# Two-layer network of FFNs and three-branch attention mixers, split float32r matmuls

A Trainium2 kernel in Tile, and a series of changes to it. Each change is traced through the code, then its result is given.

Weights stream by DMA into `raw` tiles. ACT rounds each to a float32r high part and DVE subtracts to get the low part, so a product is formed from three float32r terms on PE. `unit`, `fill` and `tick` interleave this splitting with generator tasks that drain PSUM banks, while `tc.manual_schedule()` is in force. `duo` runs K=64 halves of matmuls on two row tiles of the PE array into different banks, then swaps the banks. A Pool `memset` on `dot` waits for both tiles' first runs, and the second runs wait for that `memset`. In `wide_out` the order of `P` and `Q` alternates with `u`, so that a bank begins each call on the row tile that wrote it last.

## The inputs

The reference program's inputs, by name, type and shape:

~~~text
x: float32 [1, 256, 1024]
ffn1_norm: float32 [2, 1024]
ffn1_w1: float32 [2, 1024, 2816]
ffn1_w3: float32 [2, 1024, 2816]
ffn1_w2: float32 [2, 2816, 1024]
mix_norm: float32 [2, 1024]
w_in: float32 [2, 1024, 6752]
na_q_norm: float32 [2, 64]
na_k_norm: float32 [2, 64]
na_rpb: float32 [2, 8, 15, 31]
gla_gf_up: float32 [2, 16, 256]
gla_gf_bias: float32 [2, 256]
gla_gb_up: float32 [2, 16, 256]
gla_gb_bias: float32 [2, 256]
gla_out_norm: float32 [2, 128]
mla_cq_norm: float32 [2, 256]
mla_ckv_norm: float32 [2, 256]
mla_w_uq: float32 [2, 256, 768]
mla_w_ukv: float32 [2, 256, 1024]
mla_q_norm: float32 [2, 192]
mla_k_norm: float32 [2, 192]
w_br_na: float32 [2, 512, 1024]
w_br_gla: float32 [2, 512, 1024]
w_br_mla: float32 [2, 512, 1024]
w_out: float32 [2, 1024, 1024]
ffn2_norm: float32 [2, 1024]
ffn2_w1: float32 [2, 1024, 2816]
ffn2_w3: float32 [2, 1024, 2816]
ffn2_w2: float32 [2, 2816, 1024]
~~~

## The kernel

This version passes the check below. Parts that the changes do not touch are left out, as marked.

~~~python
import numpy as np
import concourse.bass as bass
import concourse.tile as tile
from concourse import mybir
F32 = mybir.dt.float32
F32R = mybir.dt.float32r
BF = mybir.dt.bfloat16
I32 = mybir.dt.int32
AF = mybir.ActivationFunctionType
ALU = mybir.AluOpType
AX = mybir.AxisListType
DEPTH = 2
D = 1024
SEQ = 256
DFF = 2816
NCH = DFF // 256
NB = DFF // 128
EPS = 1e-6
GATE0 = 416
GATEN = 408
SPLIT_AHEAD = 2
RAW_BUFS = 3
HL_BUFS = 4
S2_BUFS = 31
ROW = {}
# ... lines 26 to 29 left out
ROWN = _o
COL = {"naq": 0, "nak": 1, "gf": 2, "gb": 4}
COLN = 6
class Task:
    def __init__(self, gen, wait):
        self.gen, self.wait, self.done = gen, wait, False
def body(tc, T):
# ... lines 37 to 39 left out
    with ctx:
        ctx.enter_context(tc.manual_schedule())
        cst = ctx.enter_context(tc.tile_pool(name="cst", bufs=1))
        wp = ctx.enter_context(tc.tile_pool(name="wp", bufs=1))
        sp = ctx.enter_context(tc.tile_pool(name="sp", bufs=1))
        sm = ctx.enter_context(tc.tile_pool(name="sm", bufs=1))
        pp = ctx.enter_context(tc.tile_pool(name="pp", bufs=1, space=bass.MemoryType.PSUM))
        PE, ACT, DVE, POOL = nc.tensor, nc.scalar, nc.vector, nc.gpsimd
        def s2(shape=(128, 512), dt=F32):
            return sp.tile(list(shape), dt, name="s2", tag="s2", bufs=S2_BUFS)
        def small(n, dt=F32, tag="sm", bufs=24):
            return sm.tile([128, n], dt, name=tag, tag=tag, bufs=bufs)
        def bank(tag, bufs):
            return pp.tile([128, 512], F32, name=tag, tag=tag, bufs=bufs)
# ... lines 54 to 57 left out
        for l in range(DEPTH):
            W = T["layers"][l]
# ... lines 60 to 63 left out
            def add(nm):
                for kh in range(2):
                    units.append((W["in_" + nm][kh], 2048))
# ... lines 67 to 71 left out
            add("nq")
            units.append((W["ukv"], 2048))
            add("gv")
            add("nk")
            for j in range(2):
                units.append((W["in_qk"][j], 2048))
            for g in range(4):
                for kh in range(2):
                    units.append((W["in_g"][g, kh], 4 * GATEN))
            for h in range(2):
                for kh in range(2):
                    units.append((W["in_late"][h, kh], 2048))
            for b in ("na", "mla", "gla"):
                for h in range(2):
                    units.append((W["br_" + b][h], 2048))
            for u in range(4):
                units.append((W["out"][u], 2048))
            for c in range(NB):
                units.append((W["f2_w13"][c], 2048))
            for u in range(NCH):
                units.append((W["f2_w2"][u], 2048))
        NU = len(units)
        raws, hls = {}, {}
        st = {"dma": 0, "hi": 0, "lo": 0, "next": 0}
        def dma_to(i):
            while st["dma"] <= min(i, NU - 1):
                j = st["dma"]
                ap, F = units[j]
                r = wp.tile([128, 2048], F32, name="raw", tag="raw", bufs=RAW_BUFS)
                if j == 0:
                    for q in range(4):
                        nc.sync.dma_start(out=r[:, q * 512:q * 512 + 512], in_=ap[:, q * 512:q * 512 + 512])
                else:
                    nc.sync.dma_start(out=r[:, :F], in_=ap)
                raws[j] = r
                st["dma"] += 1
        def half(p):
            j, h = divmod(p, 2)
            F = units[j][1]
            return j, h, slice(h * F // 2, (h + 1) * F // 2)
        def emit_hi():
            j, h, sl = half(st["hi"])
            dma_to(j)
            if h == 0:
                hls[j] = wp.tile([128, 2, 2048], F32R, name="hl", tag="hl", bufs=HL_BUFS)
            ACT.activation(out=hls[j][:, 0, sl], in_=raws[j][:, sl], func=AF.Copy)
            st["hi"] += 1
        def emit_lo():
            j, h, sl = half(st["lo"])
            hl, r = hls[j], raws[j]
            DVE.tensor_tensor(out=hl[:, 1, sl], in0=r[:, sl], in1=hl[:, 0, sl].bitcast(F32), op=ALU.subtract)
            st["lo"] += 1
            if h == 1:
                del raws[j]
                dma_to(j + RAW_BUFS)
        def split_to(n):
            n = min(n, 2 * NU)
            while st["lo"] < n:
                if st["hi"] == st["lo"]:
                    emit_hi()
                emit_lo()
        def unit():
            i = st["next"]
            st["next"] += 1
            split_to(2 * i + 3)
            return hls[i]
        def fill():
            lim = 2 * min(st["next"] + SPLIT_AHEAD, NU)
            while st["lo"] < st["hi"]:
                emit_lo()
            for _ in range(2 if st["hi"] < lim - 1 else 1):
                if st["hi"] < lim:
                    emit_hi()
        tasks = []
        def step(tk):
            try:
                tk.wait = next(tk.gen) or 1
            except StopIteration:
                tk.done = True
                tasks.remove(tk)
        def tick(fill_last=False):
            if not fill_last:
                fill()
            for tk in list(tasks):
                if tk.done:
                    continue
                tk.wait -= 1
                if tk.wait <= 0:
                    step(tk)
            if fill_last:
                fill()
        def spawn(gen, wait=1):
            tk = Task(gen, wait)
            tasks.append(tk)
            return tk
        def finish(tk):
            while not tk.done:
                step(tk)
        x = cst.tile([128, 2, D], F32, name="x")
        idt = cst.tile([128, 128], F32, name="idt")
        xT = cst.tile([128, 2, 2, 8, 128], F32R, name="xT")
        gates = cst.tile([128, 2, 2048], F32, name="gates")
        rope = cst.tile([128, 2, 2, 64], F32, name="rope")
        am = cst.tile([128, 64], I32, name="am")
        aT = [cst.tile([128, 2, 2, 128], F32, name=f"aT{t}") for t in range(2)]
        gcol = cst.tile([128, 8], F32, name="gcol")
        mhalf = cst.tile([128, 16], F32, name="mhalf")
        ones = cst.tile([128, 1], F32, name="ones")
        zT = cst.tile([32, 2, 256], F32R, name="zT")
        def load_consts():
            nc.sync.dma_start(out=rope, in_=T["rope"])
            nc.sync.dma_start(out=am, in_=T["am"])
            for t in range(2):
                POOL.memset(aT[t], 0.0)
        def load_gain(ap):
            g = small(8, tag="gain", bufs=2)
            nc.sync.dma_start(out=g, in_=ap)
            return g
        params = {}
        def load_params(l):
            W = T["layers"][l]
            row = sp.tile([128, ROWN], F32, name="row", tag="row", bufs=1)
            nc.sync.dma_start(out=row, in_=W["row"].partition_broadcast(128))
            col = sp.tile([128, COLN], F32, name="col", tag="col", bufs=2)
            nc.sync.dma_start(out=col, in_=W["col"])
            gup = sp.tile([32, 512], F32, name="gup", tag="gup", bufs=1)
            nc.sync.dma_start(out=gup, in_=W["gup"])
            params[l] = (row, col, gup)
        def junk(n):
            return sp.tile([128, 512], BF, name="junk", tag="junk", bufs=1)[:, :n]
        def split_bank(ps, hi, lo, n=512):
            ACT.activation(out=hi, in_=ps, func=AF.Copy)
            DVE.tensor_tensor(out=lo, in0=ps, in1=hi.bitcast(F32), op=ALU.subtract)
        rs_x = {}
        rs_sq, rs_b, ss_x = {}, {}, {}
        def xdst(t, h):
            return [xT[:, t, w, 4 * h:4 * h + 4, :].rearrange("p k n -> p (k n)") for w in range(2)]
        def norm_task(t, h, G):
            sl = slice(h * 512, h * 512 + 512)
# ... lines 211 to 216 left out
            for k in range(4):
                kk = 4 * h + k
                ACT.activation(out=xT[:, t, 0, kk, :], in_=ps[:, k * 128:(k + 1) * 128], func=AF.Copy,
                               scale=G[:, kk:kk + 1])
            for k in range(4):
                kk = 4 * h + k
                DVE.scalar_tensor_tensor(out=xT[:, t, 1, kk, :], in0=ps[:, k * 128:(k + 1) * 128],
                                         scalar=G[:, kk:kk + 1], in1=xT[:, t, 0, kk, :].bitcast(F32),
                                         op0=ALU.mult, op1=ALU.subtract)
            ACT.activation(out=junk(512), in_=x[:, t, sl], func=AF.Square, accum_out=ss_x[t][:, h:h + 1])
            if h == 1:
                rs_tk[t] = spawn(rs_task(t))
        rs_tk = {}
        def rs_task(t):
            ss = ss_x[t]
            DVE.tensor_tensor(out=ss[:, 0:1], in0=ss[:, 0:1], in1=ss[:, 1:2], op=ALU.add)
            r = rs_x[t] = small(1)
            DVE.tensor_scalar(ss[:, 1:2], ss[:, 0:1], 1.0 / D, EPS, op0=ALU.mult, op1=ALU.add)
            POOL.tensor_tensor(out=r, in0=ss[:, 1:2], in1=mhalf[:, 0:1], op=ALU.pow)
            yield 1
            for count in (64, 256):
                q = rs_sq[t, count] = small(1)
                DVE.tensor_scalar(q, r, r, 1.0 / count, op0=ALU.mult, op1=ALU.mult)
        def rs_ready():
            for t in range(2):
                finish(rs_tk[t])
        def rs_bcast():
            rs_ready()
            ps = tr_t()
            for t in range(2):
                PE.transpose(ps[:, t * 128:t * 128 + 128], rs_x[t].to_broadcast([128, 128]), idt)
            o = rs_b["x"] = sp.tile([128, 256], F32, name="rsb", tag="rsb", bufs=1)
            ACT.activation(out=o, in_=ps[:, :256], func=AF.Copy)
        def start_first():
            POOL.memset(mhalf, -0.5)
            POOL.memset(ones, 1.0)
            ACT.activation(out=junk(1), in_=ones, func=AF.Copy)
            nc.scalar.dma_start(out=gcol, in_=T["gcol"])
            nc.gpsimd.dma_start(out=idt, in_=T["ident"])
            xr = [s2((128, 2, 256)) for _ in range(4)]
            for j in range(2):
                raws[j] = wp.tile([128, 2048], F32, name="raw", tag="raw", bufs=RAW_BUFS)
            for q in range(4):
                sl = slice(q * 512, q * 512 + 512)
                nc.sync.dma_start(out=xr[q], in_=T["xT"][:, 2 * q:2 * q + 2, :])
                nc.sync.dma_start(out=raws[0][:, sl], in_=units[0][0][:, sl])
            for p in range(2):
# ... lines 264 to 266 left out
            hl = hls[0] = wp.tile([128, 2, 2048], F32R, name="hl", tag="hl", bufs=HL_BUFS)
# ... lines 268 to 271 left out
            def part(acc, hl, ks, b):
                o = acc[b][:, :256].rearrange("p (t n) -> p t n", t=2)
                for k in ks:
                    a = k * 256 + b * 128
                    mm(o, hl[:, 0, a:a + 128], xT[:, :, 0, k, :], k == 0, False)
                    mm(o, hl[:, 0, a:a + 128], xT[:, :, 1, k, :], False, False)
                    mm(o, hl[:, 1, a:a + 128], xT[:, :, 0, k, :], False, k == 7)
            accs = [[at_t(), at_t()], [acc_t(), acc_t()]]
            raw0 = raws[0]
            for q in range(4):
                sl = slice(q * 512, q * 512 + 512)
                ks = (2 * q, 2 * q + 1)
                for k in ks:
                    ACT.activation(out=xT[:, :, 0, k, :], in_=xr[q][:, k % 2, :].rearrange("p (t n) -> p t n", t=2),
                                   func=AF.Copy, scale=gcol[:, k:k + 1])
                ACT.activation(out=hl[:, 0, sl], in_=raw0[:, sl], func=AF.Copy)
                for k in ks:
                    DVE.scalar_tensor_tensor(out=xT[:, :, 1, k, :],
                                             in0=xr[q][:, k % 2, :].rearrange("p (t n) -> p t n", t=2),
                                             scalar=gcol[:, k:k + 1], in1=xT[:, :, 0, k, :].bitcast(F32),
                                             op0=ALU.mult, op1=ALU.subtract)
                DVE.tensor_tensor(out=hl[:, 1, sl], in0=raw0[:, sl], in1=hl[:, 0, sl].bitcast(F32), op=ALU.subtract)
                for b in range(2):
                    part(accs[0], hl, ks, b)
            st["next"] = 2
            for p in range(2):
                split_to(3 + p)
                for b in range(2):
                    part(accs[1], hls[1], range(4 * p, 4 * p + 4), b)
                if p == 0:
                    split_to(4)
            split_to(6)
            for t in range(2):
                ss_x[t] = small(2)
                for h in range(2):
                    ACT.activation(out=junk(512), in_=x[:, t, h * 512:h * 512 + 512], func=AF.Square,
                                   accum_out=ss_x[t][:, h:h + 1])
            for t in range(2):
                rs_tk[t] = run(rs_task(t))
                step(rs_tk[t])
            return accs
        def X(hl, k, t):
            return xT[:, t, hl, k, :]
        def mm(out, lhsT, rhs, start, stop):
            return PE.matmul(out=out, lhsT=lhsT, rhs=rhs, start=start, stop=stop, skip_group_check=True).ins
        HALF = (slice(0, 64), slice(64, 128))
        dot = cst.tile([1, 4], F32, name="dot")
        SYNC = mybir.DependencyInfo(mybir.DependencyClass.Sync, mybir.DependencyReason.DATA)
        def duo(P, Q, between=None):
            gate = {}
            for second in (False, True):
                for n, pair in enumerate(zip(*((Q, P) if second else (P, Q)))):
                    last = [None, None]
                    for i in range(len(pair[0][0])):
                        for r in range(2):
                            ops, start, stop = pair[r]
                            out, lhsT, rhs = ops[i]
                            last[r] = mm(out, lhsT[HALF[r]], rhs[HALF[r]], start and not second and i == 0,
                                         stop and second and i == len(ops) - 1)
                            if second and i == 0:
                                tc.add_manual_dep(last[r], gate[n], SYNC, reason="the other row tile's run in this bank")
                    if not second:
                        g = POOL.memset(dot[:, n:n + 1], 0.0).ins
                        for r in range(2):
                            tc.add_manual_dep(g, last[r].name, SYNC, reason="both row tiles' runs")
                        gate[n] = g.name
                    if between is not None and not (second and n == len(P) - 1):
                        between()
        def burst(acc, lh, hl, ks, t, N, start, stop, k0=0):
            n = len(ks)
            for i, k in enumerate(ks):
                a, b = (i + k0) * N, (i + k0 + 1) * N
                mm(acc, lh(0, k, t), hl[:, 0, a:b], start and i == 0, False)
                mm(acc, lh(0, k, t), hl[:, 1, a:b], False, False)
                mm(acc, lh(1, k, t), hl[:, 0, a:b], False, stop and i == n - 1)
        def run(g):
            return spawn(g)
        def drain(f, t, acc):
            g = f(t, acc)
            if g is None:
                return None
            return run(g)
        def dense8(N, evac, pre=None, between=None):
            tks = []
            if pre is not None:
                ua, ub = unit(), unit()
                for t in range(2):
                    for h in range(2):
                        finish(pre[t, h])
                    acc = acc_t()
                    burst(acc[:, :N], X, ua, range(4), t, N, True, False)
                    tick(t == 0)
                    burst(acc[:, :N], X, ub, range(4, 8), t, N, False, True)
                    tks.append(drain(evac, t, acc))
                    tick()
                return tks
            accs = [acc_t(), acc_t()]
            for kh in range(2):
                u = unit()
                for t in range(2):
                    if kh == 0 and between:
                        between(t)
                    burst(accs[t][:, :N], X, u, range(4 * kh, 4 * kh + 4), t, N, kh == 0, kh == 1)
                    if kh:
                        tks.append(drain(evac, t, accs[t]))
                    tick()
            return tks
        def wide_out(first, lhs, nu, done):
            accs = {}
            hold = []
            for u in range(nu):
                hl = unit()
                if u >= nu - 2:
                    hold.append((u, hl))
                    continue
                if u == 0:
                    for t in range(2):
                        accs[t] = (acc_t(), acc_t())
                P, Q = (wide_runs(accs[t], lhs, u, hl, t) for t in range(2))
                duo(*((Q, P) if u % 2 else (P, Q)), between=tick)
                tick()
            for t in range(2):
                for h in range(2):
                    for u, hl in hold:
                        for kk in range(2):
                            a = kk * 1024 + h * 512
                            mm(accs[t][h], lhs(0, u, kk, t), hl[:, 0, a:a + 512], False, False)
                            mm(accs[t][h], lhs(0, u, kk, t), hl[:, 1, a:a + 512], False, False)
                            mm(accs[t][h], lhs(1, u, kk, t), hl[:, 0, a:a + 512], False, u == nu - 1 and kk == 1)
                    done(t, h, accs[t][h])
                    tick(True)
        def wide_runs(acc, lhs, u, hl, t):
            runs = []
            for h in range(2):
                ops = []
                for kk in range(2):
                    sl = slice(kk * 1024 + h * 512, kk * 1024 + h * 512 + 512)
                    for x_, w_ in ((0, 0), (0, 1), (1, 0)):
                        ops.append((acc[h], lhs(x_, u, kk, t), hl[:, w_, sl]))
                runs.append((ops, u == 0, False))
            return runs
        def ffn(norms, after, prefetch, first=None, out=None):
            uT = {}
            def tform(i, hl, t):
                acc = acc_t()
                burst(acc[:, :256], X, hl, range(8), t, 256, True, True)
                s = s2((128, 128))
                if not rs_tk[t].done and t not in rs_x:
                    step(rs_tk[t])
                ACT.activation(out=s, in_=acc[:, :128], func=AF.Silu, scale=rs_x[t])
                DVE.scalar_tensor_tensor(out=s, in0=acc[:, 128:256], scalar=rs_x[t], in1=s,
                                         op0=ALU.mult, op1=ALU.mult)
                return s
            def tr_task(us):
                ps = tr_t().rearrange("p (k t n) -> p k t n", k=2, t=2)
                for t in range(2):
                    for i in range(2):
                        PE.transpose(ps[:, i, t, :], us[i, t], idt)
                for i in range(2):
                    o = uT[i] = s2((128, 2, 256), F32R)
                    split_bank(ps[:, i].rearrange("p t n -> p (t n)"), o[:, 0, :], o[:, 1, :])
                return
                yield
            def fdrain(i, a, b=None):
                g = s2((128, 2, 256))
                rb = rs_b["x"]
                if b is None:
                    for j in range(2):
                        ACT.activation(out=g[:, j, :], in_=a[j][:, 256:], func=AF.Copy)
                        DVE.tensor_tensor(out=g[:, j, :], in0=a[j][:, :256], in1=g[:, j, :], op=ALU.add)
                    POOL.tensor_tensor(out=g, in0=g, in1=rb[:, None, :].to_broadcast([128, 2, 256]), op=ALU.mult)
                    yield 1
                else:
                    DVE.tensor_tensor(out=g[:, 0, :], in0=a, in1=rb, op=ALU.mult)
                    DVE.tensor_tensor(out=g[:, 1, :], in0=b, in1=rb, op=ALU.mult)
                ACT.activation(out=g[:, 0, :], in_=g[:, 0, :], func=AF.Silu)
                yield 1
                DVE.tensor_tensor(out=g[:, 0, :], in0=g[:, 0, :], in1=g[:, 1, :], op=ALU.mult)
                o = uT[i] = s2((128, 2, 256), F32R)
                ACT.activation(out=o[:, 0, :], in_=g[:, 0, :], func=AF.Copy)
                yield 1
                DVE.tensor_tensor(out=o[:, 1, :], in0=g[:, 0, :], in1=o[:, 0, :].bitcast(F32), op=ALU.subtract)
            def fform(i):
                hl = unit()
                acc = [(at_t() if i == 3 else acc_t()) for _ in range(2)]
                for b in range(2):
                    o = acc[b].rearrange("p (w t n) -> p w t n", w=2, t=2)
                    for k in range(8):
                        a = k * 256 + b * 128
                        both = xT[:, :, :, k, :].rearrange("p t w n -> p w t n")
                        mm(o, hl[:, 0, a:a + 128], both, k == 0, False)
                        mm(o[:, 0], hl[:, 1, a:a + 128], xT[:, :, 0, k, :], False, k == 7)
                    if b == 0:
                        tick()
                if i == 2:
                    rs_bcast()
                    for j in range(2):
                        drains[j] = run(fdrain(j, first[j][0][:, :256], first[j][1][:, :256]))
                drains[i] = run(fdrain(i, acc))
                tick()
            def fform_pair(i):
                runs, accs = [], []
                for j in (i, i + 1):
                    hl = unit()
                    acc = [at_t() if i // 2 % 2 == 0 else acc_t() for _ in range(2)]
                    accs.append(acc)
                    runs.append([])
                    for b in range(2):
                        o = acc[b].rearrange("p (w t n) -> p w t n", w=2, t=2)
                        ops = []
                        for k in range(8):
                            a = k * 256 + b * 128
                            both = xT[:, :, :, k, :].rearrange("p t w n -> p w t n")
                            ops.append((o, hl[:, 0, a:a + 128], both))
                            ops.append((o[:, 0], hl[:, 1, a:a + 128], xT[:, :, 0, k, :]))
                        runs[-1].append((ops, True, True))
                duo(*runs, between=tick)
                if i == 2:
                    rs_bcast()
                    finish(utr)
                for j in range(2):
                    drains[i + j] = run(fdrain(i + j, accs[j]))
                tick()
            us, drains = {}, {}
            if first is None:
                h2 = [unit(), unit()]
                for t in range(2):
                    finish(norms[t, 0])
                    finish(norms[t, 1])
                    for i in range(2):
                        us[i, t] = tform(i, h2[i], t)
                        tick(t == 0)
                utr = spawn(tr_task(us), 99)
            if first is not None:
                for i in (2, 3):
                    fform(i)
            for i in range(2 if first is None else 4, NB, 2):
                fform_pair(i)
                if i == 4:
                    prefetch()
                    if first is not None:
                        load_consts()
            def lhs(hl, u, kk, t):
                if 2 * u + kk in drains:
                    finish(drains.pop(2 * u + kk))
                return uT[2 * u + kk][:, hl, t * 128:t * 128 + 128]
            def done(t, h, acc):
                w = 512 if out is None else 256
                for a in range(0, 512, w):
                    sl = slice(h * 512 + a, h * 512 + a + w)
                    DVE.scalar_tensor_tensor(out=x[:, t, sl], in0=acc[:, a:a + w], scalar=0.5, in1=x[:, t, sl],
                                             op0=ALU.mult, op1=ALU.add)
                    if out is not None:
                        nc.sync.dma_start(out=out[t * 128:(t + 1) * 128, sl], in_=x[:, t, sl])
                if out is None:
                    after(t, h)
            wide_out(True, lhs, NCH, done)
        def mixer(l, norms, after, prefetch):
            W = T["layers"][l]
            row, col, gup = params.pop(l)
            R = {k: row[:, a:b] for k, (a, b) in ROW.items()}
            gqk_na = small(1)
# ... lines 534 to 536 left out
            def pow_(ss, n):
                r = small(n)
                POOL.tensor_tensor(out=r[:, :n], in0=ss[:, :n], in1=mhalf[:, :n], op=ALU.pow)
                return r
            def mean(ss, n, count, t=None):
                DVE.tensor_scalar(ss[:, :n], ss[:, :n], 1.0 / count if t is None else rs_sq[t, count], EPS,
                                  op0=ALU.mult, op1=ALU.add)
            def ev_gr(t, acc):
                s = sg[t] = s2()
                ACT.activation(out=s, in_=acc, func=AF.Silu, scale=rs_x[t])
                POOL.tensor_tensor(out=s.rearrange("p (h v) -> p h v", h=4),
                                   in0=s.rearrange("p (h v) -> p h v", h=4),
                                   in1=R["gn"][:, None, :].to_broadcast([128, 4, 128]), op=ALU.mult)
            def ev_m(t, acc):
# ... lines 551 to 558 left out
                c = cn[t] = s2()
                for j, nm in enumerate(("cq", "ckv")):
                    sl = slice(j * 256, j * 256 + 256)
                    DVE.scalar_tensor_tensor(out=c[:, sl], in0=acc[:, sl], scalar=r[:, j:j + 1], in1=R[nm],
                                             op0=ALU.mult, op1=ALU.mult)
            cT = {}
            def c_task(deps):
                for d in deps:
                    finish(d)
                yield 1
                for j in range(2):
# ... lines 570 to 577 left out
            def ev_r(t, acc):
                r = rl[t] = small(96, tag="rl", bufs=2)
                DVE.tensor_scalar(r, acc[:, :96], rs_x[t], None, op0=ALU.mult)
                ACT.activation(out=gates[:, t, :GATE0], in_=acc[:, 96:512], func=AF.Copy, scale=rs_x[t])
                ssr[t] = small(1)
                ACT.activation(out=junk(64), in_=r[:, :64], func=AF.Square, accum_out=ssr[t])
            def ev_g(g):
                def f(t, acc):
                    a = GATE0 + g * GATEN
                    ACT.activation(out=gates[:, t, a:a + GATEN], in_=acc[:, :GATEN], func=AF.Copy, scale=rs_x[t])
                return f
# ... lines 589 to 603 left out
            def ev_copy(dst):
                def f(t, acc):
                    dst[t] = s2()
                    ACT.activation(out=dst[t], in_=acc, func=AF.Copy, scale=rs_x[t])
                return f
            def ev_v(t, acc):
                v = s2()
                ACT.activation(out=v, in_=acc, func=AF.Copy, scale=rs_x[t])
                yield 3
                for j in range(4):
                    if t == 0:
                        nav[j] = s2()
                    k0 = min(max(16 * j - 8, 0), 32)
                    for r in range(2):
                        nc.sync.dma_start(out=nav[j][64 * t + 32 * r:64 * t + 32 * r + 32, :],
                                            in_=v[64 * r + k0:64 * r + k0 + 32, :])
            yT = {}
            def normalise(P, sums):
                rs = small(2)
                DVE.reciprocal(rs, sums)
                for t in range(2):
                    (POOL if t else DVE).tensor_scalar(P[:, t, :], P[:, t, :], rs[:, t:t + 1], None, op0=ALU.mult)
            def p_trans(P):
                ps = tr_t().rearrange("p (b t n) -> p b t n", b=2, t=2)
                for t in range(2):
                    for b in range(2):
                        PE.transpose(ps[:, b, t, :], P[:, t, b * 128:b * 128 + 128], idt)
                hi, lo = s2((128, 2, 256), F32R), s2((128, 2, 256), F32R)
                split_bank(ps.rearrange("p b t n -> p b (t n)"), hi, lo)
                return hi, lo
            def ysplit(ps, key, j):
                hi, lo = s2(dt=F32R), s2(dt=F32R)
                split_bank(ps, hi, lo)
                yT[key, j] = (hi, lo)
            def four(src, base):
                ps = tr_t().rearrange("p (k t n) -> p k t n", k=2, t=2)
                for t in range(2):
                    for k in range(2):
                        a = base + k * 128
                        PE.transpose(ps[:, k, t, :], src[t][:, a:a + 128], idt)
                return ps.rearrange("p k t n -> p k (t n)")
            naT = {}
            def na_tr(nm, deps):
                for d in deps:
                    finish(d)
                yield 1
                for j in range(2):
                    ps = four([nqk[nm, 0], nqk[nm, 1]], j * 256)
                    o = naT[nm, j] = s2((128, 2, 256))
                    if nm == "q":
                        ACT.activation(out=o.rearrange("p k (c r) -> p k r c", r=4),
                                       in_=ps.rearrange("p k (r c) -> p k r c", r=4), func=AF.Copy, scale=gqk_na)
                    else:
                        DVE.tensor_copy(o, ps)
                    yield 1
            def na_chain(deps):
                for d in deps:
                    finish(d)
                bias = {}
                def bias_load(p):
                    if p < 4:
                        bias[p] = s2((128, 2, 2, 128))
                        nc.sync.dma_start(out=bias[p], in_=W["bias"][p])
# ... lines 667 to 669 left out
                for i in range(4 + 2):
                    if i < 4:
                        bias_load(i + 1)
                        q, k = naT["q", i // 2], naT["k", i // 2]
                        ps = [at_t()[:, :256].rearrange("p (g n) -> p g n", g=2) for _ in range(2)]
                        for g in range(2):
                            for s in range(2):
                                r = slice(s * 64, s * 64 + 64)
                                for jj in range(2):
# ... lines 679 to 681 left out
                                    o = ps[s][jj * 64:jj * 64 + 64, g, :].rearrange("p (r c) -> p r c", r=4)
                                    mm(o, q[r, i % 2, j * 64:j * 64 + 64], kj, True, True)
                        m, sm_ = small(4), small(4)
                        P = s2((128, 2, 2, 128))
                        Ps[i], sums[i] = P, sm_
                        b = bias.pop(i)
                        for s in range(2):
                            for g in range(2):
# ... lines 690 to 699 left out
                    if i >= 2:
                        p = i - 2
                        ps = at_t()
                        PT = PTs.pop(p)
                        for j in range(4):
                            for s in range(2):
                                h = 2 * p + s
                                o = ps[s * 64:s * 64 + 64, :256].rearrange("p (r c) -> p c r", r=4)
                                mm(o[:, 16 * j:16 * j + 16, :], nav[j][:, h * 64:h * 64 + 64],
                                   PT[:, s, j // 2, (j % 2) * 64:(j % 2) * 64 + 64], True, True)
                        if p % 2 == 0:
                            yT["na", p // 2] = (s2(dt=F32R), s2(dt=F32R))
# ... lines 712 to 714 left out
                    if i < 4:
                        rs = small(4)
                        DVE.reciprocal(rs, sums[i])
                        P4 = Ps[i].rearrange("p s g n -> p (s g) n")
                        POOL.tensor_tensor(out=P4, in0=P4, in1=rs[:, :, None].to_broadcast([128, 4, 128]), op=ALU.mult)
                    if 1 <= i < 5:
                        P = Ps.pop(i - 1)
# ... lines 722 to 725 left out
                        PT = PTs[i - 1] = s2((128, 2, 2, 128))
                        if i % 2:
                            ACT.activation(out=PT, in_=ps, func=AF.Copy)
                        else:
                            DVE.tensor_copy(PT, ps)
                    yield 1
            mq, mk, mv, mr = {}, {}, {}, {}
            def ev_uq(t, accs):
                ss = small(4)
                for h in range(4):
                    a = accs[h // 2]
                    ACT.activation(out=junk(192), in_=a[:, (h % 2) * 192:(h % 2) * 192 + 192], func=AF.Square,
                                   accum_out=ss[:, h:h + 1])
# ... lines 739 to 743 left out
                for h in range(4):
                    a, o = accs[h // 2], (h % 2) * 192
                    DVE.scalar_tensor_tensor(out=mq[t][:, h * 128:h * 128 + 128], in0=a[:, o:o + 128],
                                             scalar=r[:, h:h + 1], in1=R["qn"][:, :128], op0=ALU.mult, op1=ALU.mult)
                    DVE.scalar_tensor_tensor(out=mr[t][:, h, :], in0=a[:, o + 128:o + 192],
                                             scalar=r[:, h:h + 1], in1=R["qn"][:, 128:], op0=ALU.mult, op1=ALU.mult)
            def ev_ukv(t, accs):
                ss = small(4)
                for h in range(4):
                    a = accs[h // 2]
                    ACT.activation(out=junk(128), in_=a[:, (h % 2) * 256:(h % 2) * 256 + 128], func=AF.Square,
                                   accum_out=ss[:, h:h + 1])
# ... lines 756 to 789 left out
            def mla_chain(deps):
# ... lines 791 to 822 left out
                for i in range(2 + 2):
                    if i < 2:
# ... lines 825 to 844 left out
                        for s in range(2):
                            h = 2 * i + s
                            P = Ps[h] = s2((128, 2, 256))
# ... lines 848 to 852 left out
                    if i >= 2:
                        p = i - 2
                        ps = at_t().rearrange("p (k n) -> p k n", k=2)
                        for s in range(2):
                            h = 2 * p + s
                            PT = PTs.pop(h)
# ... lines 859 to 930 left out
            def gla_chain(deps):
# ... lines 932 to 964 left out
                S = {}
# ... lines 966 to 1060 left out
            def sig_task():
                for q in range(4):
                    for t in range(2):
                        sl = slice(q * 512, q * 512 + 512)
                        ACT.activation(out=gates[:, t, sl], in_=gates[:, t, sl], func=AF.Sigmoid)
                        yield 1
            sig_tk = spawn(sig_task())
            late = {}
            def ev_late(h):
                def f(t, acc):
                    late[h, t] = s2()
                    ACT.activation(out=late[h, t], in_=acc, func=AF.Sigmoid, scale=rs_x[t])
                return f
# ... lines 1074 to 1098 left out
            def mix_task(h, t):
                m = mixed.pop((h, t))
                ps = tr_t()
                for k in range(4):
                    PE.transpose(ps[:, k * 128:k * 128 + 128], m[:, k * 128:k * 128 + 128], idt)
                split_bank(ps, *xdst(t, h))
                return
                yield
# ... lines 1107 to 1111 left out
            branch(2, "gla")
            def lhs(hl, u, kk, t):
                finish(mt[u // 2, t])
                return X(hl, 2 * u + kk, t)
            def done(t, h, acc):
                sl = slice(h * 512, h * 512 + 512)
                DVE.tensor_tensor(out=x[:, t, sl], in0=acc, in1=x[:, t, sl], op=ALU.add)
                after(t, h)
            wide_out(True, lhs, 4, done)
        def spawner(ap, into, params_of=None):
            G = []
            def f(t, h):
                into[t, h] = spawn(norm_task(t, h, G[0]), 1)
            def prefetch():
                G.append(load_gain(ap))
                if params_of is not None:
                    load_params(params_of)
            return f, prefetch
        first = start_first()
        n = None
        for l in range(DEPTH):
            W = T["layers"][l]
# ... lines 1134 to 1141 left out
def _tok(a):
    return np.ascontiguousarray(a)
def _k4(w):
    n = w.shape[1]
    return _tok(w.reshape(2, 4, 128, n).transpose(0, 2, 1, 3).reshape(2, 128, 4 * n))
def _kt(w, kk):
    k, n = w.shape
    return _tok(w.reshape(k // (128 * kk), kk, 128, n).transpose(0, 2, 1, 3).reshape(k // (128 * kk), 128, kk * n))
def _rel_index():
    j, q, p = np.arange(4)[:, None, None], np.arange(64)[:, None], np.arange(128)
    r, c = q % 4, 16 * j + q // 4
    k0 = np.clip(16 * j - 8, 0, 32)
    kr, kc = p // 32, k0 + p % 32
    c0 = np.clip(c - 8, 0, 48)
    ok = (kc >= c0) & (kc < c0 + 16)
    dr = np.broadcast_to(kr - r + 7, ok.shape)
    dc = np.clip(kc - c + 15, 0, 30)
    return dr, dc, ok
def _rope():
    half = 32
    import jax
    import jax.numpy as jnp
    with jax.default_device(jax.devices("cpu")[0]):
        inv = 10000.0 ** (-jnp.arange(half, dtype=jnp.float32) / half)
        ang = jnp.arange(SEQ, dtype=jnp.float32)[:, None] * inv[None, :]
        cos, sin = np.asarray(jnp.cos(ang)), np.asarray(jnp.sin(ang))
    a = np.stack([np.concatenate([cos, cos], 1), np.concatenate([-sin, sin], 1)], 1)
    return _tok(a.reshape(2, 128, 2, 64).transpose(1, 0, 2, 3)).astype(np.float32)
def layout(inp):
    A = {}
# ... lines 1172 to 1179 left out
    for l in range(DEPTH):
# ... lines 1181 to 1214 left out
        col[:, 0] = np.tile(inp["na_q_norm"][l], 2)
        col[:, 1] = np.tile(inp["na_k_norm"][l], 2)
# ... lines 1217 to 1226 left out
_OUTS = [((1, SEQ, D), "float32")]
def kernel(**inputs):
# ... lines 1229 to 1232 left out
    T = {"layers": [{} for _ in range(DEPTH)]}
    for name, a in arrays.items():
        ap = nc.dram_tensor("in_" + name, a.shape, mybir.dt.from_np(a.dtype), kind="ExternalInput").ap()
# ... lines 1236 to 1239 left out
    T["out"] = nc.dram_tensor("out_x", (SEQ, D), F32, kind="ExternalOutput").ap()
# ... lines 1241 to 1245 left out
~~~

## The check

Each version is built for the chip and then run in the instruction-level simulator with its race detector on. The run must end, and the outputs must be finite and agree with the reference within bounds. A version can fail by a data race (a PSUM bank conflict among them), a semaphore race, a deadlock, NaN or inf, wrong values, a read of memory that it has not written, or a refusal by the build. The simulator fills memory that was never written with NaN and refuses most reads of bytes that still belong to an earlier tile. Tile gives a tile its slot at its first write; tiles of one tag take their slots in the order in which the code first writes them, while other ready work may be reordered; a deadlock over slots is found when the kernel is built.

## Change 1, to the kernel above

~~~diff
--- before.py
+++ after.py
@@ -315,28 +315,35 @@
         def mm(out, lhsT, rhs, start, stop):
             return PE.matmul(out=out, lhsT=lhsT, rhs=rhs, start=start, stop=stop, skip_group_check=True).ins
         HALF = (slice(0, 64), slice(64, 128))
-        dot = cst.tile([1, 4], F32, name="dot")
         SYNC = mybir.DependencyInfo(mybir.DependencyClass.Sync, mybir.DependencyReason.DATA)
         def duo(P, Q, between=None):
-            gate = {}
+            flat = [[(run, i) for run in R for i in range(len(run[1]))] for R in (P, Q)]
+            assert len(flat[0]) == len(flat[1]) and len(P) == len(Q) == 2
+            last, come = {}, set()
+            def half(run, i, r, second):
+                bank, ops, start, stop = run
+                out, lhsT, rhs = ops[i]
+                ins = mm(out, lhsT[HALF[r]], rhs[HALF[r]], start and not second and i == 0,
+                         stop and second and i == len(ops) - 1)
+                if i == 0:
+                    other = last.get((bank, 1 - r)) or left.get((bank, 1 - r))
+                    if other is not None:
+                        tc.add_manual_dep(ins, other, SYNC, reason="the other row tile's matmuls into this bank")
+                if i == len(ops) - 1:
+                    last[bank, r] = ins.name
             for second in (False, True):
-                for n, pair in enumerate(zip(*((Q, P) if second else (P, Q)))):
-                    last = [None, None]
-                    for i in range(len(pair[0][0])):
-                        for r in range(2):
-                            ops, start, stop = pair[r]
-                            out, lhsT, rhs = ops[i]
-                            last[r] = mm(out, lhsT[HALF[r]], rhs[HALF[r]], start and not second and i == 0,
-                                         stop and second and i == len(ops) - 1)
-                            if second and i == 0:
-                                tc.add_manual_dep(last[r], gate[n], SYNC, reason="the other row tile's run in this bank")
-                    if not second:
-                        g = POOL.memset(dot[:, n:n + 1], 0.0).ins
-                        for r in range(2):
-                            tc.add_manual_dep(g, last[r].name, SYNC, reason="both row tiles' runs")
-                        gate[n] = g.name
-                    if between is not None and not (second and n == len(P) - 1):
+                for n, (a, b) in enumerate(zip(*(flat[::-1] if second else flat))):
+                    half(*a, 0, second)
+                    half(*b, 1, second)
+                    if between is not None and (second, n + 1) != (True, len(flat[0])) and (
+                            (n + 1) % (len(flat[0]) // 2) == 0):
                         between()
+            for (bank, r), name in last.items():
+                left.pop((bank, r), None)
+            for R, r in ((P, 1), (Q, 0)):
+                for run in R:
+                    left[run[0], r] = last[run[0], r]
+        left = {}
         def burst(acc, lh, hl, ks, t, N, start, stop, k0=0):
             n = len(ks)
             for i, k in enumerate(ks):
@@ -387,8 +394,7 @@
                 if u == 0:
                     for t in range(2):
                         accs[t] = (acc_t(), acc_t())
-                P, Q = (wide_runs(accs[t], lhs, u, hl, t) for t in range(2))
-                duo(*((Q, P) if u % 2 else (P, Q)), between=tick)
+                duo(*(wide_runs(accs[t], lhs, u, hl, t, u) for t in range(2)), between=tick)
                 tick()
             for t in range(2):
                 for h in range(2):
@@ -400,7 +406,7 @@
                             mm(accs[t][h], lhs(1, u, kk, t), hl[:, 0, a:a + 512], False, u == nu - 1 and kk == 1)
                     done(t, h, accs[t][h])
                     tick(True)
-        def wide_runs(acc, lhs, u, hl, t):
+        def wide_runs(acc, lhs, u, hl, t, n):
             runs = []
             for h in range(2):
                 ops = []
@@ -408,7 +414,7 @@
                     sl = slice(kk * 1024 + h * 512, kk * 1024 + h * 512 + 512)
                     for x_, w_ in ((0, 0), (0, 1), (1, 0)):
                         ops.append((acc[h], lhs(x_, u, kk, t), hl[:, w_, sl]))
-                runs.append((ops, u == 0, False))
+                runs.append((acc[h].tensor.name, ops, u == 0, False))
             return runs
         def ffn(norms, after, prefetch, first=None, out=None):
             uT = {}
@@ -484,7 +490,7 @@
                             both = xT[:, :, :, k, :].rearrange("p t w n -> p w t n")
                             ops.append((o, hl[:, 0, a:a + 128], both))
                             ops.append((o[:, 0], hl[:, 1, a:a + 128], xT[:, :, 0, k, :]))
-                        runs[-1].append((ops, True, True))
+                        runs[-1].append((acc[b].tensor.name, ops, True, True))
                 duo(*runs, between=tick)
                 if i == 2:
                     rs_bcast()
~~~

The change drops `duo`'s Pool `memset` gate on `dot`, interleaves the row tiles over flattened runs with direct matmul-to-matmul dependencies kept in `last` and `left`, and stops swapping `P` and `Q` in `wide_out`. Two things are to be checked: whether `add_manual_dep` between two PE matmuls orders both row tiles' writes to a bank, and whether `left` covers each row-tile switch between successive `duo` calls.

With `first` given, the first `duo` call is `fform_pair(4)`, on four `at_t()` banks. A run has 16 ops, so each flattened list has 32 entries. In the first pass row tile 1 writes the bank of `Q[0]` in entries 0 to 15. The 32 matmuls on `P[1]` and `Q[1]` follow, then `flat[::-1]` lets row tile 0 write the bank of `Q[0]`.

The `tc.add_manual_dep` edge in `half` joins these two matmuls. Both ends are on PE, whose queue already puts the earlier one first, so no semaphore wait is emitted. The removed `POOL.memset` made PE wait for another engine. The Trainium skill (PSUM — Partial Sum Buffer) leaves ordering row tiles on one bank to software, and 32 matmuls of distance are no wait.

At a call's end `left` keeps row tile 1 for the banks of `P` and 0 for those of `Q`. The next `wide_out` call starts each bank on the opposite tile and finds its entry. Each of these switches is named, but by the same PE-to-PE edge. The pair inside the first call is met first: a data race.

Verdict: it fails with a data race.

Result: the version failed with a data race.

~~~text
PsumBankConflict: PSUM bank conflict (core 0): PE WRITE(ta_408) and the earlier PE WRITE(ta_408) both use PSUM bank 3, partitions 0-31, and nothing orders them: the earlier instruction is PE instruction #194 and engine PE is only synchronized with PE instructions through #162. PSUM collision: two Tensor Engine matmuls from different row tiles (stationary operands at SBUF partitions 64 and 0, tiling mode 64x128) write the same PSUM bank quadrant (partitions 0-127 and 0-127) without ordering. The PE array runs different row tiles of one tiling mode concurrently; on trn2 this is NRT error 1004 (PSUM_COLLISION) at 4 or more fp32 columns per matmul and silently wrong sums at 1-2 columns. Order the two with a semaphore wait, or put them on different banks. (neuron-cc's scheduler fences such pairs, in a pass concourse does not run; Tile serializes the accesses to each PSUM bank.)
[cut]
~~~

## Change 2, to the kernel above

~~~diff
--- before.py
+++ after.py
@@ -473,7 +473,7 @@
                 runs, accs = [], []
                 for j in (i, i + 1):
                     hl = unit()
-                    acc = [at_t() if i // 2 % 2 == 0 else acc_t() for _ in range(2)]
+                    acc = [(at_t() if first is not None and j == 3 else acc_t()) for _ in range(2)]
                     accs.append(acc)
                     runs.append([])
                     for b in range(2):
~~~

The change makes `fform_pair` take its PSUM banks from `acc_t()` except when `first` is given and `j == 3`, in place of alternating between `at_t()` and `acc_t()` by pair. Two things are to be checked: whether four `acc_t()` tiles can be live at once in one `duo` call, and whether `fdrain`'s reads of one pair's banks are issued before the next pair's first matmuls.

`fform_pair` starts at `i` 2 when `first` is None and at 4 otherwise, so `first is not None and j == 3` is never true there. Every call takes four `acc_t()` tiles. `wide_out` already holds four: `accs[t] = (acc_t(), acc_t())` for both `t`, open from `u == 0` until `done`. Four therefore fit in one `duo` call.

After `duo`, two `fdrain` tasks are spawned with `wait` 1, and the closing `tick()` steps both. Before its first `yield 1`, each emits the ACT copy of columns 256 to 511 and the DVE add for both of its banks. All four banks are thus read before the next call writes any tile. With `first` given, the `tick()` ending `fform(2)` emits the reads of `first[1]` and of its own two tiles before pair 4; otherwise `tform` itself reads each of its `acc_t()` tiles before pair 2.

Apart from `s2` slots, whose order is as before, these reads need only instructions issued earlier, so the slots come free. PE's wait for them puts the next pair's row tiles behind the old pair's. Pair 20 hands its slots to `wide_out` by its own closing `tick()`. Within a call the `POOL.memset` gate still separates the two passes.

Verdict: it passes the check.

Result: the version passed the check.

## Change 3, on top of change 2

~~~diff
--- before.py
+++ after.py
@@ -315,28 +315,34 @@
         def mm(out, lhsT, rhs, start, stop):
             return PE.matmul(out=out, lhsT=lhsT, rhs=rhs, start=start, stop=stop, skip_group_check=True).ins
         HALF = (slice(0, 64), slice(64, 128))
-        dot = cst.tile([1, 4], F32, name="dot")
         SYNC = mybir.DependencyInfo(mybir.DependencyClass.Sync, mybir.DependencyReason.DATA)
         def duo(P, Q, between=None):
-            gate = {}
+            flat = [[(run, i) for run in R for i in range(len(run[1]))] for R in (P, Q)]
+            assert len(flat[0]) == len(flat[1]) and len(P) == len(Q) == 2
+            last, come = {}, set()
+            def half(run, i, r, second):
+                bank, ops, start, stop = run
+                out, lhsT, rhs = ops[i]
+                ins = mm(out, lhsT[HALF[r]], rhs[HALF[r]], start and not second and i == 0,
+                         stop and second and i == len(ops) - 1)
+                if i == 0:
+                    other = last.get((bank, 1 - r)) or left.get((bank, 1 - r))
+                    if other is not None:
+                        tc.add_manual_dep(ins, other, SYNC, reason="the other row tile's matmuls into this bank")
+                if i == len(ops) - 1:
+                    last[bank, r] = ins.name
             for second in (False, True):
-                for n, pair in enumerate(zip(*((Q, P) if second else (P, Q)))):
-                    last = [None, None]
-                    for i in range(len(pair[0][0])):
-                        for r in range(2):
-                            ops, start, stop = pair[r]
-                            out, lhsT, rhs = ops[i]
-                            last[r] = mm(out, lhsT[HALF[r]], rhs[HALF[r]], start and not second and i == 0,
-                                         stop and second and i == len(ops) - 1)
-                            if second and i == 0:
-                                tc.add_manual_dep(last[r], gate[n], SYNC, reason="the other row tile's run in this bank")
-                    if not second:
-                        g = POOL.memset(dot[:, n:n + 1], 0.0).ins
-                        for r in range(2):
-                            tc.add_manual_dep(g, last[r].name, SYNC, reason="both row tiles' runs")
-                        gate[n] = g.name
-                    if between is not None and not (second and n == len(P) - 1):
-                        between()
+                for a, b in zip(*(flat[::-1] if second else flat)):
+                    half(*a, 0, second)
+                    half(*b, 1, second)
+                if not second and between is not None:
+                    between()
+            for (bank, r), name in last.items():
+                left.pop((bank, r), None)
+            for R, r in ((P, 1), (Q, 0)):
+                for run in R:
+                    left[run[0], r] = last[run[0], r]
+        left = {}
         def burst(acc, lh, hl, ks, t, N, start, stop, k0=0):
             n = len(ks)
             for i, k in enumerate(ks):
@@ -408,7 +414,7 @@
                     sl = slice(kk * 1024 + h * 512, kk * 1024 + h * 512 + 512)
                     for x_, w_ in ((0, 0), (0, 1), (1, 0)):
                         ops.append((acc[h], lhs(x_, u, kk, t), hl[:, w_, sl]))
-                runs.append((ops, u == 0, False))
+                runs.append((acc[h].tensor.name, ops, u == 0, False))
             return runs
         def ffn(norms, after, prefetch, first=None, out=None):
             uT = {}
@@ -452,24 +458,6 @@
                 yield 1
                 DVE.tensor_tensor(out=o[:, 1, :], in0=g[:, 0, :], in1=o[:, 0, :].bitcast(F32), op=ALU.subtract)
             def fform(i):
-                hl = unit()
-                acc = [(at_t() if i == 3 else acc_t()) for _ in range(2)]
-                for b in range(2):
-                    o = acc[b].rearrange("p (w t n) -> p w t n", w=2, t=2)
-                    for k in range(8):
-                        a = k * 256 + b * 128
-                        both = xT[:, :, :, k, :].rearrange("p t w n -> p w t n")
-                        mm(o, hl[:, 0, a:a + 128], both, k == 0, False)
-                        mm(o[:, 0], hl[:, 1, a:a + 128], xT[:, :, 0, k, :], False, k == 7)
-                    if b == 0:
-                        tick()
-                if i == 2:
-                    rs_bcast()
-                    for j in range(2):
-                        drains[j] = run(fdrain(j, first[j][0][:, :256], first[j][1][:, :256]))
-                drains[i] = run(fdrain(i, acc))
-                tick()
-            def fform_pair(i):
                 runs, accs = [], []
                 for j in (i, i + 1):
                     hl = unit()
@@ -484,11 +472,13 @@
                             both = xT[:, :, :, k, :].rearrange("p t w n -> p w t n")
                             ops.append((o, hl[:, 0, a:a + 128], both))
                             ops.append((o[:, 0], hl[:, 1, a:a + 128], xT[:, :, 0, k, :]))
-                        runs[-1].append((ops, True, True))
+                        runs[-1].append((acc[b].tensor.name, ops, True, True))
                 duo(*runs, between=tick)
                 if i == 2:
                     rs_bcast()
-                    finish(utr)
+                    if first is not None:
+                        for j in range(2):
+                            drains[j] = run(fdrain(j, first[j][0][:, :256], first[j][1][:, :256]))
                 for j in range(2):
                     drains[i + j] = run(fdrain(i + j, accs[j]))
                 tick()
@@ -501,16 +491,15 @@
                     for i in range(2):
                         us[i, t] = tform(i, h2[i], t)
                         tick(t == 0)
-                utr = spawn(tr_task(us), 99)
-            if first is not None:
-                for i in (2, 3):
-                    fform(i)
-            for i in range(2 if first is None else 4, NB, 2):
-                fform_pair(i)
+                utr = spawn(tr_task(us), 2)
+            for i in range(2, NB, 2):
+                fform(i)
                 if i == 4:
                     prefetch()
                     if first is not None:
                         load_consts()
+                    if first is None:
+                        finish(utr)
             def lhs(hl, u, kk, t):
                 if 2 * u + kk in drains:
                     finish(drains.pop(2 * u + kk))
~~~

The change orders `duo`'s row tiles by direct PE dependencies with one `between` call, forms all later chunks in pairs through one `fform`, and finishes `utr` after `i == 4`. Two things are to be checked: whether the `last` and `left` dependencies order both row tiles' writes to each bank, and whether `rs_bcast`'s `tr_t()` tile can get a slot before `fdrain` reads `first`'s banks.

`duo` runs `P` on row tile 0 and `Q` on 1, then swaps them. `wide_out` still alternates `(Q, P)` with `(P, Q)`, so its banks change row tile only inside a call. There the edge from `last` joins two PE matmuls; queue order already meets it, so no semaphore wait separates the tiles. That is a race, but it needs the kernel to run, and the build comes first.

With `first` given, `fform(2)` begins while two `at_t()` and two `acc_t()` tiles of `first` are unread. Its `duo` writes two more `acc_t()` for `j` 2 and two `at_t()` for `j` 3. Each tile is [128, 512] F32, one 2 KiB bank, so all 8 banks of PSUM are held.

`rs_bcast()` then needs a ninth for its `PE.transpose`. Banks come free only through `fdrain`. `fdrain` for 0 and 1 writes its `g` by multiplying by `rs_b["x"]`, which ACT copies from the transposes. `fdrain` for 2 and 3 opens by writing its own `g`; all four are `s2` tiles, first written in code order, so these come after the `g` of 0 and 1. The transposes wait for a bank, the bank for `fdrain`, `fdrain` for that copy, and the copy for the transposes: a deadlock.

Verdict: it deadlocks.

Result: the version deadlocked.

~~~text
DeadlockException: Deadlock detected!
Tile raw_455 (needed by I-456, InstDMACopy from kernel.py::105) is waiting for a slot of tag 'raw' (without tag= or offset=, a tile's tag is its name) of pool 'wp' (bufs=3); all of that tag's slots are held by raw_249, raw_276, raw_428.
Tile ta_422 (needed by I-423, InstMatmult from kernel.py::247) is waiting for a slot of tag 'ta' (without tag= or offset=, a tile's tag is its name) of pool 'pp' (bufs=4); all of that tag's slots are held by ta_111, ta_112, ta_281, ta_282.
If the tiles on a line above must be live at the same time, raise bufs= for their tag or give some of them another tag.
  line 1230, in kernel: with tile.TileContext(nc) as tc:
~~~
